# A change to a kernel

A Trainium2 kernel in raw Bass. Each change is traced through the code before it is run; then its result is given, and at the end why.

## The inputs

From the reference program:

~~~python
D_MODEL = 1024
BATCH = 1
SEQ = 256
DEPTH = 1
D_POOL = D_MODEL
POOL_GROUPS = 4
POOL_GROUP_DIM = D_POOL // POOL_GROUPS
POOL_WINDOWS = (2, 4, 8, 16)
D_MLSTM = D_MODEL
MLSTM_HEADS = 4
HEAD_DIM = D_MLSTM // MLSTM_HEADS
N_DIRS = 2
CONV_WIDTH = 5
CHUNK = 128
N_BRANCHES = 2
EPS = 1e-6
NEG_INIT = -1e30
SPLIT_SIZES = (D_POOL, D_POOL, D_MLSTM, D_MLSTM, D_MLSTM, D_MLSTM, D_MLSTM,
               2 * N_DIRS * MLSTM_HEADS, D_MODEL, D_MODEL)
D_IN = 2 * D_POOL + 5 * D_MLSTM + 2 * N_DIRS * MLSTM_HEADS + N_BRANCHES * D_MODEL
DEPTH_2 = 2
NORM_EPS = 1e-6
ROPE_THETA = 10000.0
Q_BLOCK = 128
A_HEADS = 8
A_HEAD_DIM = 64
IDX_HEADS = 8
IDX_DIM = 64
DSA_TOPK_MAX = 256
B_HEADS = 8
B_HEAD_DIM = 64
MOBA_BLOCK = 256
MOBA_TOPK = 3
MOBA_Q_CHUNK = 16
EVEN_IN_COLS = int(sum(EVEN_COLS))
EVEN_SPLITS = tuple(int(c) for c in np.cumsum(EVEN_COLS)[:-1])
EVEN_OUT_COLS = A_HEADS * A_HEAD_DIM + B_HEADS * B_HEAD_DIM
C_HEADS = 16
C_NOPE = 64
C_ROPE = 32
C_V = 64
def setup_inputs(seed=0):
    out = dict(first_inputs(seed))
    for name, value in second_inputs(seed + 1).items():
        if name != "x":
            out[name + "_2"] = value
    return out
def setup_inputs(seed=0):
    import zlib
    import numpy as np
    out = dict(_drawn_inputs(seed))
    spreads = {}
    factors = {'conv_qk_b': 6.537,
     'b_igate': 8.0,
     'attn_norm_2': 3.763,
     'ffn_norm_2': 8.0,
     'final_norm_2': 2.863,
     'mla_q_norm_2': 8.0,
     'mla_kv_norm_2': 8.0,
     'peer_w_q_2': 3.795,
     'peer_sub_keys_2': 3.802,
     'peer_u_2': 4.185,
     'peer_v_2': 3.783}
    for name, (base, spread) in spreads.items():
        noise = np.random.default_rng([zlib.crc32(name.encode()), seed]).standard_normal(out[name].shape)
        drawn = base * np.exp(spread * noise) if base else spread * noise
        out[name] = __import__('jax').numpy.asarray(drawn.astype(out[name].dtype))
    for name, factor in factors.items():
        out[name] = (out[name] * factor).astype(out[name].dtype)
    return out
~~~

## The kernel

This version passes the check below. Parts that the changes do not touch are left out, as marked.

~~~python
from contextlib import ExitStack
import numpy as np
import concourse.bass as bass
from concourse import mybir
F32 = mybir.dt.float32
F32R = mybir.dt.float32r
F16 = mybir.dt.float16
B16 = mybir.dt.bfloat16
I32 = mybir.dt.int32
U32 = mybir.dt.uint32
ALU = mybir.AluOpType
ACT = mybir.ActivationFunctionType
AX = mybir.AxisListType
P = 128
S = 256
NT = S // P
D = 1024
KT = D // P
EPS = 1e-6
DMA = 16
NEG = -1e30
GONE = -3e38
HEADS = 4
HD = D // HEADS
# ... lines 25 to 29 left out
CHUNK = 512
SECTIONS = ("q", "k", "u_a", "z_a", "o", "z_b", "g_a", "g_b")
SEC = {n: i for i, n in enumerate(SECTIONS)}
NSEC = len(SECTIONS)
# ... lines 34 to 38 left out
ROPED = NPAIR * P
EV_VA, EV_VB, EV_IW = ROPED, ROPED + HDIM, ROPED + HDIM + BH * HDIM
EV_COLS = EV_IW + IH
# ... lines 42 to 44 left out
MLA_COLS = MLA_CHUNKS * MLA_CHUNK
# ... lines 46 to 48 left out
SLOTS = 4
# ... lines 50 to 81 left out
FIRST = {}
for _m, _item in enumerate(TILES):
    FIRST.setdefault(_item[0], _m)
def build(nc, ins, out):
    with ExitStack() as ctx:
# ... lines 87 to 89 left out
        def sem(name):
            return ctx.enter_context(nc.semaphore(name))
# ... lines 92 to 104 left out
        def carver():
            at = arena_at
            def carve(name, shape, dt=F32, stack=None):
                nonlocal at
                start = at
                at = start + -(-int(np.prod(shape[1:])) * (2 if dt in (F16, B16) else 4) // 32) * 32
# ... lines 111 to 114 left out
        g = {
            "carver": carver, "rounded": rounded, "sem": sem,
            "bank": ctx.enter_context(nc.psum_tensor("bank", [P, 8, 512], F32)),
# ... lines 118 to 122 left out
            "u_parts": rounded("u_parts", [P, 2, KT, S], h_at + LINE // 2 * 4),
# ... lines 124 to 130 stand in the diff
        }
        g["a_lo"], g["a_hi"] = (g["a_parts"][:, part, :, :] for part in range(2))
# ... lines 133 to 145 left out
        last = last_norm(nc, g, ins, out)
# ... lines 147 to 164 left out
def const(g, name, rows=P):
    a = CST[name]
    width = {"ident": P, "causal": SC, "freq64": 32, "freq32": 16, "iota": NKEYS}[name]
    return g["cst"][0:rows, a:a + width]
# ... lines 169 to 183 left out
def round_tile(nc, act, g, m):
    if m < len(TILES):
        slot, width = m % SLOTS, TILES[m][2]
        act.wait_ge(g["ring_loaded"][slot], DMA * (m // SLOTS + 1))
        if m >= SLOTS:
            act.wait_ge(g["used"], m - SLOTS + 1)
        nc.scalar.activation(g["tile_hi"][:, slot, 0:width], g["ring"][:, slot, 0:width], ACT.Copy).then_inc(g["hi_done"], 1)
def rest_tile(nc, dve, g, m):
    if m < len(TILES):
        slot, width = m % SLOTS, TILES[m][2]
        dve.wait_ge(g["hi_done"], m + 1)
        nc.vector.tensor_tensor(g["tile_lo"][:, slot, 0:width], g["ring"][:, slot, 0:width],
                                g["tile_hi"][:, slot, 0:width].bitcast(F32), ALU.subtract).then_inc(g["lo_done"], 1)
# ... lines 197 to 201 left out
        last = three_products(nc, out, g["tile_hi"][:, m % SLOTS, :], g["tile_lo"][:, m % SLOTS, :], hi[:, k, :], lo[:, k, :],
                              k, k == 0, k == KT - 1)
    last.then_inc(g["used"], 1)
def rows_product(nc, pe, g, m, sums, operands, chunks, half=None, ready=None):
    slot = m % SLOTS
    pe.wait_ge(g["lo_done"], m + 1)
    for i, (hi, lo, start, stop) in enumerate(operands):
        for c, cols in enumerate(chunks[i]):
            if ready is not None:
                ready(c)
            for t in range(NT):
                last = three_products(nc, sums(c, t, cols), hi, lo, g["tile_hi"][:, slot, cols], g["tile_lo"][:, slot, cols],
                                      t, start, stop)
                if half is not None and i == len(operands) - 1 and c < len(chunks[i]) - 1 and t == NT - 1:
                    last.then_inc(half, 1)
    last.then_inc(g["used"], 1)
def turn_columns(nc, g, pe, source, k, bank_at, turned):
    for t in range(NT):
        last = nc.tensor.transpose(g["bank"][:, bank_at, t * P:(t + 1) * P], source(t, k), const(g, "ident"))
    last.then_inc(turned, 1)
def turned_hi(nc, g, act, dst, k, bank_at, gain, turned, done):
    act.wait_ge(turned, k + 1)
    nc.scalar.activation(dst[:, k, :], g["bank"][:, bank_at, 0:S], ACT.Copy, scale=gain(k)).then_inc(done, 1)
def turned_lo(nc, g, dve, dst, hi, k, bank_at, gain, hi_done, done):
    dve.wait_ge(hi_done, k + 1)
    nc.vector.scalar_tensor_tensor(out=dst[:, k, :], in0=g["bank"][:, bank_at, 0:S], scalar=gain(k),
                                   in1=hi[:, k, :].bitcast(F32), op0=ALU.mult, op1=ALU.subtract).then_inc(done, 1)
def inverse_root(nc, dve, step, quarter, half_root, out):
    nc.vector.reciprocal(out, half_root).then_inc(step, 1)
    dve.wait_ge(step, 1)
# ... lines 232 to 246 left out
def first_layer(nc, g, ins):
    sb = g["sb"] = g["carver"]()
    sem, bank, x, wbuf = g["sem"], g["bank"], g["x"], g["wbuf"]
    with ExitStack() as own:
        proj_at = sb.at()
        proj = sb("proj", [P, NSEC * KT, S], stack=own)
# ... lines 253 to 260 left out
        n_hi, n_lo, n_parts = g["a_hi"], g["a_lo"], g["a_parts"]
# ... lines 262 to 283 left out
            return wbuf[:, buffer_of(half), 0:KT * CHUNK]
# ... lines 285 to 291 stand in the diff
            for dst, name in ((gate_w[:, :, :], "gate_w"), (freq_pos[:, :], "positions")):
                sp.dma_start(dst, ins[name]).then_inc(early_loaded, DMA)
            for half in range(2):
                sp.dma_start(in_buffer(half), ins["w_in"][:, half, :]).then_inc(g["in_loaded"][half], DMA)
        def later_loads(sp):
            for dst, name in ((rcount[:, :, :], "rcount"), (pick[:, :, :], "pick"),
                              (masks[:, :, :, :], "masks"), (mix[:, :, :, :], "pool_mix")):
                sp.dma_start(dst, ins[name]).then_inc(small_loaded, DMA)
            sp.dma_start(row_post[:, :], ins["rows"][ROW_POST:ROW_POST + 1, :].to_broadcast([P, D])).then_inc(small_loaded, DMA)
        EARLY, SMALL = 2 * DMA, 5 * DMA
        xn = pooled[:, :, :].rearrange("p a (b c) -> p (a b c)", c=S).rearrange("p (t d) -> p t d", t=NT)
        square_sum, quarter, half_root, rstd = norm_buffers(sb, "n0")
        square_done, std_done, scale_done, xn_done, x_turned, gate_parts = (
            sem(f"n0_{n}") for n in ("square_done", "std_done", "scale_done", "xn_done", "turned", "gate_parts"))
        pre_gain = lambda k: vec(g, "norm_pre", k)
        PIECE, SLOTS_IN = 4 * P, 4
        PIECES = 2 * KT
# ... lines 309 to 317 left out
        n_hi_done, n_lo_done, in_hi_done, in_lo_done, piece_done, bank_free, low_kept = (
            sem(n) for n in ("n_hi_done", "n_lo_done", "in_hi_done", "in_lo_done", "piece_done", "bank_free", "low_kept"))
# ... lines 320 to 335 left out
        with nc.Block() as block:
            @block.sync
            def _(sp):
# ... lines 339 to 347 left out
                for c in range(2):
                    sp.wait_ge(in_lo_done, PIECES * NSEC - KT * (1 - c))
                    sp.dma_start(in_buffer(c), ins["w_v"][:, c, :]).then_inc(g["in_loaded"][c], DMA)
                sp.wait_ge(in_lo_done, ALL)
                for m in range(SLOTS):
                    load_tile(sp, g, ins, m)
            @block.tensor
            def _(pe):
                pe.wait_ge(g["cst_loaded"], DMA)
                pe.wait_ge(xn_done, NT)
                def turn_xn(k):
                    turn_columns(nc, g, pe, lambda t, k: xn[:, t, k * P:(k + 1) * P], k, k % 4, x_turned)
                for k in range(4):
                    turn_xn(k)
                pe.wait_ge(gate_parts, 2)
                for k in range(KT):
                    pe.wait_ge(n_lo_done, k + 1)
                    for n, (w, part) in enumerate(((gate_hi, n_hi), (gate_hi, n_lo), (gate_lo, n_hi))):
# ... lines 366 to 403 left out
            def _(act):
# ... lines 405 to 415 stand in the diff
                for k in range(KT):
                    turned_hi(nc, g, act, n_hi, k, k % 4, pre_gain, x_turned, n_hi_done)
                def rounded(source, slot):
                    src, like = source
                    nc.scalar.activation(like(in_hi[:, slot, :]), src, ACT.Copy).then_inc(in_hi_done, 1)
                def behind(i, j):
                    act.wait_ge(piece_done, PIECES * i + j + 1)
                    ahead = (j + SLOTS_IN) % PIECES
                    if j in (KT - SLOTS_IN, PIECES - SLOTS_IN):
                        act.wait_ge(g["in_loaded"][ahead // KT], DMA * (i + 1 + (j + SLOTS_IN) // PIECES))
# ... lines 426 to 428 left out
                def keep_low(i, b):
                    nc.scalar.activation(proj[:, bass.ds(i * KT + 2 * b, 2), :], bank[:, 2 * (b % 2):2 * (b % 2) + 2, 0:S],
                                         ACT.Copy).then_inc(low_kept, 1)
# ... lines 432 to 509 left out
            def _(dve):
# ... lines 511 to 514 left out
                nc.vector.memset(peak[:, :], 0.0).then_inc(cleared, 1)
                dve.wait_ge(square_done, NT)
# ... lines 517 to 524 stand in the diff
                    turned_lo(nc, g, dve, n_lo, n_hi, k, k % 4, pre_gain, n_hi_done, n_lo_done)
                def rest(source, slot, count):
                    src, like = source
                    dve.wait_ge(in_hi_done, count)
                    nc.vector.tensor_tensor(like(in_lo[:, slot, :]), src, like(in_hi[:, slot, :].bitcast(F32)),
                                            ALU.subtract).then_inc(in_lo_done, 1)
# ... lines 531 to 692 left out
        return mlstm_layer(nc, g, ins, dict(section=section, conv=conv, v_one=v_one, masks=masks,
                                            row_post=row_post, lead_T=lead_T, proj=proj, sig=sig, proj_at=proj_at,
                                            mix_hi=mix_hi, mix_lo=mix_lo, pooled_hi=pooled_hi, pooled_lo=pooled_lo,
                                            pick_hi=pick_hi, peak_hi=peak_hi, peak_lo=peak_lo, v_kept=v_kept))
def mlstm_layer(nc, g, ins, b):
    sb, bank, x = g["sb"], g["bank"], g["x"]
    sem = g["early_sem"]
    section, conv, v_one = b["section"], b["conv"], b["v_one"]
    lead_T, proj = b["lead_T"], b["proj"]
    ident = const(g, "ident")
    NU = 2 * HEADS
    y_a, o_z, sig_a, sig_b = section("z_a"), section("o"), section("g_a"), section("g_b")
    a_hi, a_lo = g["a_hi"], g["a_lo"]
# ... lines 706 to 737 left out
        for grp in range(GROUPS):
# ... lines 739 to 806 left out
    def vector(dve):
# ... lines 808 to 812 left out
        def ya_rest(n):
            dve.wait_ge(s["ya_hi"], n + 1)
            nc.vector.tensor_tensor(two(a_lo, n), two(y_a, n), two(a_hi, n).bitcast(F32), ALU.subtract).then_inc(s["ya_lo"], 1)
        def gate_pool(pair):
            dve.wait_ge(g["used"], M_A + 2 * pair + 2)
            part = two(sig_a, pair)
            nc.vector.tensor_tensor(part, bank[:, 5, :], part, ALU.mult).then_inc(s["pa_kept"], 1)
# ... lines 820 to 829 left out
        def weigh(u):
            dve.wait_ge(s["decay_done"], u + 1)
            dve.wait_ge(s["scores_done"], u // 2 + 1)
            if u >= 2:
                dve.wait_ge(s["num_done"], u - 1)
            nc.vector.scalar_tensor_tensor(out=weighted[u % 2].rearrange("p s t -> p (s t)"), in0=bank[:, 4, :],
                                           scalar=HD ** -0.5, in1=decay[u % 2].rearrange("p s t -> p (s t)"),
                                           op0=ALU.mult, op1=ALU.mult).then_inc(s["weighted_done"], 1)
        def divide(u):
# ... lines 839 to 850 left out
            for t in range(NT):
                dst = heads_out[:, t, h * HD:(h + 1) * HD]
# ... lines 853 to 870 left out
            inverse_root(nc, dve, s["head_inverse"][half], head_sq[:, part], head_root[:, part], head_scale[:, part])
# ... lines 872 to 894 stand in the diff
        nc.vector.tensor_tensor(first, first, head_scale[:, 0:4].rearrange("p (t h) -> p t h", h=2).unsqueeze(3).to_broadcast([P, NT, 2, HD]),
# ... lines 896 to 901 left out
        def scaled_rest(n):
            dve.wait_ge(s["yb_hi"], n + 1)
            nc.vector.tensor_tensor(two(a_lo, n), two(o_z, n), two(a_hi, n).bitcast(F32), ALU.subtract).then_inc(s["yb_lo"], 1)
# ... lines 905 to 927 left out
        def weigh_row(n):
            cols, t = slice(n // NT * CHUNK, (n // NT + 1) * CHUNK), n % NT
            dve.wait_ge(s["out_sq"], n + 1)
            nc.vector.tensor_tensor(y[:, t, cols], bank[:, n, :], b["row_post"][:, cols], ALU.mult).then_inc(s["out_step"], 1)
# ... lines 932 to 938 left out
        def update_rows(cols):
            for t in range(NT):
# ... lines 941 to 954 stand in the diff
                nc.scalar.activation(v_one[:, t, 2 * c:2 * c + 2, 0:HD],
                                     bank[:, 4 + 2 * c + t, :].rearrange("p (h d) -> p h d", d=HD), ACT.Copy).then_inc(b["v_kept"], 1)
        for n in range(KT // 2):
            act.wait_ge(s["ya_done"], 2 * n + 2)
            nc.scalar.activation(two(a_hi, n), two(y_a, n), ACT.Copy).then_inc(s["ya_hi"], 1)
# ... lines 960 to 1053 left out
    bank, ident = g["bank"], const(g, "ident")
# ... lines 1055 to 1099 left out
    bank = g["bank"]
# ... lines 1101 to 1146 left out
    bank = g["bank"]
# ... lines 1148 to 1179 left out
            nc.vector.tensor_tensor(dst, dst, g["bank"][:, 2 * c + t, :], ALU.add).then_inc(x_done, 1)
# ... lines 1181 to 1197 left out
NORM_SEMS = ("turned", "part_hi", "part_lo", "square_done", "std_done", "rstd_step")
# ... lines 1199 to 1214 left out
def even_layer(nc, g, ins):
    sb, sem, bank, x = g["carver"](), g["early_sem"], g["bank"], g["x"]
    causal, ident = const(g, "causal"), const(g, "ident")
    a_hi, a_lo = g["a_hi"], g["a_lo"]
    proj = sb("ev_proj", [P, NT, EV_COLS])
    turned = sb("ev_turned", [P, NT, ROPED])
# ... lines 1221 to 1223 left out
    square_sum, quarter, half_root, rstd = norm_buffers(sb, "ev")
# ... lines 1225 to 1229 left out
    ns = {n: sem("n1_" + n) for n in NORM_SEMS}
# ... lines 1231 to 1233 left out
        sem(n) for n in ("ev_idx_done", "ev_relu_done", "ev_weighed", "ev_select", "ev_mask_done"))
    s = {n: sem("ev_" + n) for n in ATTN_SEMS}
    masks_made = sem("ev_masks_made")
    rows_weighed, rows_quarter = g["rows_weighed"], g["x_quarter_ready"]
    x_ready = g["x_ready"]
    g["x_ready"] = lambda eng, c: eng.wait_ge(s["x_done"], NT * (c + 1))
    gain = lambda k: vec(g, "attn_norm", k)
    M = [FIRST[f"hyb_in{c}"] for c in range(3)]
# ... lines 1242 to 1265 left out
    def tensor(pe):
        def turn_x(k):
            if k == 0:
# ... lines 1269 to 1278 stand in the diff
                for t in range(NT):
                    p = 2 * f + e
                    last = nc.tensor.transpose(bank[:, bank_at, e * S + t * P:e * S + (t + 1) * P],
# ... lines 1282 to 1296 stand in the diff
                        for t in range(NT):
# ... lines 1298 to 1342 left out
        for n, k in enumerate(order):
# ... lines 1344 to 1347 left out
            rows_product(nc, pe, g, M_OUT + n, lambda c, t, cols: bank[:, 2 * c + t, :],
                         [(a_hi[:, k, :], a_lo[:, k, :], n == 0, n == KT - 1)], [[slice(0, CHUNK), slice(CHUNK, D)]],
# ... lines 1350 to 1360 stand in the diff
        for grp in range(3):
            for k in range(KT):
                if grp == 2:
# ... lines 1364 to 1366 left out
            if grp == 0:
                act.wait_ge(ns["rstd_step"], 4)
# ... lines 1369 to 1381 left out
    def keep_fill(act, f, bank_at):
        act.wait_ge(pairs_turned, f + 1)
        nc.scalar.activation(heads_T[:, 2 * f:2 * f + 2, :].rearrange("p a t -> p (a t)"), bank[:, bank_at, :],
# ... lines 1385 to 1395 stand in the diff
        copy = lambda dst, src, scale: nc.vector.tensor_scalar(dst, src, scale, None, ALU.mult)
        count = 0
        def rope_group(grp, t):
# ... lines 1399 to 1401 left out
            dve.wait_ge(kept[t], 2 * (grp + 1))
# ... lines 1403 to 1405 left out
        for grp in range(3):
# ... lines 1407 to 1435 left out
        def between(n):
# ... lines 1437 to 1442 left out
            if n == last:
                dve.wait_ge(select, 1 + 4 * ROUNDS)
                nc.vector.tensor_scalar(score[:, :], score[:, :], GONE, -NEG, ALU.is_equal, ALU.mult).then_inc(mask_done, 1)
                dve.wait_ge(mask_done, 1)
# ... lines 1447 to 1453 stand in the diff
def mla_layer(nc, g, ins):
    sb, sem, bank, x = g["carver"](), g["late_sem"], g["bank"], g["x"]
    causal, ident = const(g, "causal"), const(g, "ident")
    a_hi, a_lo = g["a_hi"], g["a_lo"]
    QT, KVT = QR // P, KVR // P
    HEAD = NOPE + ROPE
    KR = QR + KVR
    proj = sb("mla_proj", [P, NT, MLA_COLS])
# ... lines 1462 to 1468 left out
    square_sum, quarter, half_root, rstd = norm_buffers(sb, "mla")
# ... lines 1470 to 1472 left out
    ns = {n: sem("n3_" + n) for n in NORM_SEMS}
    kept = [sem("mla_kept0"), sem("mla_kept1")]
    lat_turned, lat_hi, lat_lo, lat_square, lat_std, lat_step = (
# ... lines 1476 to 1482 left out
    gain = lambda k: vec(g, "attn_norm", KT + k)
    lat_gain = lambda k: vec(g, "q_norm", k) if k < QT else vec(g, "kv_norm", k - QT)
# ... lines 1485 to 1509 left out
    def up_evict(eng, copy, unit, t):
        eng.wait_ge(g["used"], up_last(unit))
        for dst, sums in up_chunks(unit, t):
            copy(dst, sums, lat_scale[:, 0 if unit < 2 else 1, t:t + 1]).then_inc(up_kept[t], 1)
# ... lines 1514 to 1516 left out
        return 2 * quad
    def turn_next(pe):
        x_ready(pe, 0)
        for k in range(2):
            turn_columns(nc, g, pe, lambda t, k: x[:, t, k * P:(k + 1) * P], k, k % 2, ns["turned"])
    g["turn_next"] = turn_next
    def in_kept(eng, c):
        if c < MLA_CHUNKS - 1:
            eng.wait_ge(in_part, c + 1)
# ... lines 1526 to 1532 left out
    def sync(sp):
        for name in ("mla_in", "mla_uq0", "mla_uq1", "mla_uk", "mla_uv", "mla_out"):
            load_tiles(sp, g, ins, name)
    def tensor(pe):
        def turn_x(k):
            if k % 4 == 0:
                x_ready(pe, k // 4)
            turn_columns(nc, g, pe, lambda t, k: x[:, t, k * P:(k + 1) * P], k, k % 2, ns["turned"])
        def sums_free(c):
            if c == 1:
                x_ready(pe, 1)
        for k in range(KT):
            pe.wait_ge(ns["part_lo"], k + 1)
            rows_product(nc, pe, g, M_IN + k, in_sums, [(a_hi[:, k, :], a_lo[:, k, :], k == 0, k == KT - 1)], [CUTS],
                         in_part if k == KT - 1 else None, sums_free if k == 0 else None)
            if k < KT - 2:
                turn_x(k + 2)
        def turn_latent(k):
            for t in range(NT):
                pe.wait_ge(kept[t], ((k + 1) * P - 1) // MLA_CHUNK + 1)
            turn_columns(nc, g, pe, lambda t, k: proj[:, t, k * P:(k + 1) * P], k, k % 4, lat_turned)
        for k in range(4):
            turn_latent(k)
        for t in range(NT):
            pe.wait_ge(kept[t], MLA_CHUNKS)
        def part(k, first, last):
            return a_hi[:, k, :], a_lo[:, k, :], k == first, k == last
        for k in range(QT):
            pe.wait_ge(lat_lo, k + 1)
# ... lines 1562 to 1580 left out
        for f in range(CH):
            if f >= 4:
                pe.wait_ge(pairs_kept[f % 2], (f - 4) // 2 + 1)
            for i in range(2):
                for t in range(NT):
                    source = keys[:, t, f, :] if i else q[:, t, f * HEAD:(f + 1) * HEAD]
# ... lines 1587 to 1603 left out
        for k in range(KT):
# ... lines 1605 to 1608 left out
            rows_product(nc, pe, g, M_OUT + k, lambda c, t, cols: bank[:, 2 * c + t, :],
                         [(a_hi[:, k, :], a_lo[:, k, :], k == 0, k == KT - 1)], [HALVES], s["half_done"] if k == KT - 1 else None)
    def scalar(act):
        copy = lambda dst, src, scale: nc.scalar.activation(dst, src, ACT.Copy, scale=scale)
        for k in range(KT):
            turned_hi(nc, g, act, a_hi, k, k % 2, gain, ns["turned"], ns["part_hi"])
            if k == 1:
                g["act_keeps_sums"]()
            if k >= 1:
                round_tile(nc, act, g, M_IN + k - 2 + SLOTS)
            if k == 3:
                squares_scalar(nc, g, act, ns, x_ready, junk, square_sum)
            if k == 5:
                root_scalar(nc, act, ns, quarter[:, :], half_root[:, :])
        round_tile(nc, act, g, M_IN + KT - 2 + SLOTS)
        act.wait_ge(ns["rstd_step"], 4)
        for c in range(MLA_CHUNKS):
            in_kept(act, c)
            copy(proj[:, 0, CUTS[c]], in_sums(c, 0, None), rstd[:, 0:1]).then_inc(kept[0], 1)
        for k in range(KT):
            turned_hi(nc, g, act, a_hi, k, k % 4, lat_gain, lat_turned, lat_hi)
            if k >= 3:
                round_tile(nc, act, g, M_UP + k)
            if k == 3:
                for t in range(NT):
                    act.wait_ge(kept[t], MLA_CHUNKS)
# ... lines 1635 to 1650 left out
        for k in range(KT):
            round_tile(nc, act, g, M_OUT + k + SLOTS)
    def vector(dve):
        copy = lambda dst, src, scale: nc.vector.tensor_scalar(dst, src, scale, None, ALU.mult)
        for k in range(KT):
            turned_lo(nc, g, dve, a_lo, a_hi, k, k % 2, gain, ns["part_hi"], ns["part_lo"])
            if k == 0:
                g["dve_keeps_sums"]()
            if k >= 1:
                if k == 1:
                    rest_tile(nc, dve, g, M_IN + SLOTS - 2)
                rest_tile(nc, dve, g, M_IN + k - 2 + SLOTS)
            if k == 5:
                root_vector(nc, dve, ns, square_sum[:, :], quarter[:, :], half_root[:, :], rstd[:, :])
        rest_tile(nc, dve, g, M_IN + KT - 2 + SLOTS)
        for c in range(MLA_CHUNKS):
            in_kept(dve, c)
            copy(proj[:, 1, CUTS[c]], in_sums(c, 1, None), rstd[:, 1:2]).then_inc(kept[1], 1)
        count = 0
        for k in range(KT):
            turned_lo(nc, g, dve, a_lo, a_hi, k, k % 4, lat_gain, lat_hi, lat_lo)
            if k >= 3:
                rest_tile(nc, dve, g, M_UP + k)
            if k == 3:
                for t in range(NT):
# ... lines 1676 to 1712 left out
        def last_rests(f):
            if f in (2, 6, 10):
# ... lines 1715 to 1721 stand in the diff
def expert_layer(nc, g, ins, i):
    sb, bank, x = g["carver"](), g["bank"], g["x"]
    sem = g["sem"] if i == 0 else g["late_sem"]
    ident = const(g, "ident")
    tag = f"e{i}"
    U, V = ins[f"peer_u{i}"], ins[f"peer_v{i}"]
    M_Q, M_U, M_V = FIRST[f"peer_q{i}"], FIRST[f"peer_u{i}"], FIRST[f"peer_v{i}"]
# ... lines 1729 to 1737 left out
    TURN_BANKS = (0, 1, 4, 5)
# ... lines 1739 to 1746 left out
    square_sum, quarter, half_root, rstd = norm_buffers(sb, tag)
# ... lines 1748 to 1750 left out
    xn = flat(24, 32).rearrange("p (t d) -> p t d", t=NT)
    q_hi, q_lo = (g["rounded"](f"{tag}_q_{n}", [P, KT, S], hidden_at + row * S * 4) for n, row in (("hi", 32), ("lo", 40)))
# ... lines 1753 to 1756 left out
    h_lo, h_hi = (g["u_parts"][:, part, :, :] for part in range(2))
    hidden_hi, hidden_lo = g["hidden_hi"], g["hidden_lo"]
    lo_done, hi_done, used = g["lo_done"], g["hi_done"], g["used"]
    gain = lambda k: vec(g, "ffn_norm", i * KT + k)
    keys_loaded = sem(f"{tag}_keys_loaded")
    ns = {n: sem(f"{tag}n_" + n) for n in NORM_SEMS}
    xn_done, xn_turned, h_hi_done, h_lo_done = (sem(f"{tag}_{n}") for n in ("xn_done", "xn_turned", "h_hi_done", "h_lo_done"))
# ... lines 1764 to 1825 left out
    def weigh(dve, half, n, b, weights_done, weighted):
        dve.wait_ge(weights_done, n + 1)
        part = hidden[:, half * HALF:(half + 1) * HALF, bass.ds(GROUP * n, GROUP)]
        nc.vector.scalar_tensor_tensor(out=part, in0=bank[:, 2 + b, 0:GROUP * HALF].rearrange("p (m a) -> p a m", m=GROUP),
                                       scalar=1.0 / WEIGHT_ONE, in1=part, op0=ALU.mult, op1=ALU.mult).then_inc(weighted, 1)
# ... lines 1831 to 1836 left out
    at = 0
# ... lines 1838 to 1851 left out
    def tensor(pe):
        def turn_x(k):
            if k % 4 == 0:
                x_ready(pe, k // 4)
            turn_columns(nc, g, pe, lambda t, k: x[:, t, k * P:(k + 1) * P], k, TURN_BANKS[k % 4], ns["turned"])
        for k in range(4):
            turn_x(k)
        def seed(t):
            for c in range(2):
                nc.tensor.matmul(sums(t, c), ident, x[:, t, c * CHUNK:(c + 1) * CHUNK], start=True, stop=False, skip_group_check=True)
        def turn_normed(first):
            for k in range(first, first + 4):
                turn_columns(nc, g, pe, lambda t, k: xn[:, t, k * P:(k + 1) * P], k, TURN_BANKS[k % 4], xn_turned)
        def parts_ready(k):
            pe.wait_ge(ns["part_lo"], k + 1)
            if k < 4:
                turn_x(k + 4)
        x_ready(pe, 1)
        seed(1)
        for j in range(HALVES):
# ... lines 1872 to 1875 left out
            if j == 6:
                pe.wait_ge(xn_done, NT)
# ... lines 1878 to 1947 left out
                values(r, j, False)
        for j in range(STEP):
            values(ROUNDS - 1, j, j == STEP - 1)
    def scalar(act):
        for k in range(KT):
            turned_hi(nc, g, act, q_hi, k, TURN_BANKS[k % 4], gain, ns["turned"], ns["part_hi"])
        squares_scalar(nc, g, act, ns, x_ready, junk, square_sum)
        root_scalar(nc, act, ns, quarter[:, :], half_root[:, :])
        for j in range(HALVES):
            if j == 7:
                for k in range(4):
                    turned_hi(nc, g, act, h_hi, k, TURN_BANKS[k % 4], gain, xn_turned, h_hi_done)
            if j == 10:
                for k in range(4, KT):
                    turned_hi(nc, g, act, h_hi, k, TURN_BANKS[k % 4], gain, xn_turned, h_hi_done)
            if j % 2:
                act.wait_ge(used, M_Q + j + 1)
                nc.scalar.activation(q_T[:, j - 1:j + 1, :].rearrange("p a t -> p (a t)"), bank[:, 2 + j // 2 % 2, :], ACT.Copy).then_inc(q_kept, 1)
            round_tile(nc, act, g, M_Q + j + SLOTS)
        act.wait_ge(ns["rstd_step"], 4)
        for f in range(1, 8, 2):
            act.wait_ge(sc_done, f + 1)
            nc.scalar.activation(half_scores[:, f // 4, (f % 4) * 4:(f % 4) * 4 + 4, :].rearrange("p j n -> p (j n)"),
                                 bank[:, f % 4, :], ACT.Copy, scale=rstd[:, f // 4:f // 4 + 1]).then_inc(sc_kept[1], 1)
        act.sem_inc(bank_free, 2)
        def rounded_u(r, j):
            slot = (M_U + j) % SLOTS
            act.wait_ge(g["ring_loaded"][slot], DMA * (2 * r + (M_U + j + SLOTS) // SLOTS + 1))
# ... lines 1976 to 2023 left out
        def keep_sums(c):
            v_ready(act, NT * (c + 1))
            nc.scalar.activation(x[:, 1, c * CHUNK:(c + 1) * CHUNK], sums(1, c), ACT.Copy).then_inc(x_done[c], 1)
        if i == 0:
            keep_sums(0)
            g["act_keeps_sums"] = lambda: keep_sums(1)
# ... lines 2030 to 2037 stand in the diff
        for j in range(HALVES - 1):
            if j == 7:
                for k in range(4):
                    turned_lo(nc, g, dve, h_lo, h_hi, k, TURN_BANKS[k % 4], gain, h_hi_done, h_lo_done)
            if j == 10:
                for k in range(4, KT):
                    turned_lo(nc, g, dve, h_lo, h_hi, k, TURN_BANKS[k % 4], gain, h_hi_done, h_lo_done)
            rest_tile(nc, dve, g, M_Q + j + SLOTS)
        for f in range(0, 8, 2):
            dve.wait_ge(sc_done, f + 1)
            nc.vector.tensor_scalar(half_scores[:, f // 4, (f % 4) * 4:(f % 4) * 4 + 4, :].rearrange("p j n -> p (j n)"),
                                    bank[:, f % 4, :], rstd[:, f // 4:f // 4 + 1], None, ALU.mult).then_inc(sc_kept[0], 1)
# ... lines 2050 to 2194 left out
    sb, sem = g["carver"](), g["late_sem"]
# ... lines 2196 to 2202 left out
    gain = sb("f_gain", [P, D])
    root_warm = sb("f_root_warm", [P, 1])
    junk, y = (g["carver"]()(f"f_{n}", [P, NT, D]) for n in ("junk", "y"))
    half_sum, quarter, half_root, rstd = (sb(f"f_{n}", [P, NT, 2] if n == "half_sum" else [P, NT])
                                          for n in ("half_sum", "quarter", "half_root", "rstd"))
# ... lines 2208 to 2238 left out
        def weigh_row(n):
            t, cols = n // 2, slice(n % 2 * CHUNK, (n % 2 + 1) * CHUNK)
            dve.wait_ge(square_done, n + 1)
            nc.vector.tensor_tensor(y[:, t, cols], sums(t, n % 2), gain[:, cols], ALU.mult).then_inc(scaled, 1)
# ... lines 2243 to 2293 left out
    at = {"u_a": 0, "z_a": D, "q": 2 * D, "k": 3 * D, "v": 4 * D, "o": 5 * D, "z_b": 6 * D,
          "g_a": 7 * D + 16, "g_b": 8 * D + 16}
# ... lines 2296 to 2346 left out
    ins = {n: nc.dram_tensor(f"in_{n}", v.shape, mybir.dt.from_np(v.dtype), kind="ExternalInput").ap()
           for n, v in arrays.items()}
# ... lines 2349 to 2352 left out
~~~

## The check

Each version is built for the chip and then run in the instruction-level simulator with its race detector on. The run must end, and the outputs must be finite and agree with the reference within bounds. A version can fail by a data race, a semaphore race, a deadlock, NaN or inf, wrong values, a read of memory that it has not written, or a refusal by the build. The simulator fills memory that was never written with NaN and refuses most reads of bytes that still belong to an earlier tile. The race detector takes semaphore waits and drains, with what follows from them, as order. Queue order serves between TensorE's matmuls and transposes, except in the row-tile case below; on another engine it does not order a compute instruction's write after an earlier compute instruction's read, whatever the distance. It also counts as data races, when nothing orders them, two engines on one PSUM bank and 32-partition quadrant, reads included; two matmuls from different row tiles of one tiling mode into one bank and quadrant; and two Pool instructions in which different Q7 cores both read or both write the same 16 partitions, the cores being counted from each operand's start partition. A wait on an engine's compute instruction covers its earlier compute instructions. Most reads of SBUF or PSUM bytes last written under another tensor's name are refused, padding included.

## Change 1, to the kernel above

~~~diff
--- before.py
+++ after.py
@@ -124,7 +124,7 @@
             "hidden_hi": rounded("hidden_hi", [P, SLOTS, S], x_at),
             "hidden_lo": rounded("hidden_lo", [P, SLOTS, S], x_at + SLOTS * S * 4),
             "vec": vectors, "cst": cst, "trig": trig,
-            "vec_loaded": sem("vec_loaded"), "cst_loaded": sem("cst_loaded"), "x_loaded": sem("x_loaded"),
+            "vec_loaded": sem("vec_loaded"), "cst_loaded": sem("cst_loaded"), "x_loaded": [sem("x_loaded0"), sem("x_loaded1")],
             "in_loaded": [sem(f"in_loaded{b}") for b in range(2)],
             "ring_loaded": [sem(f"ring_loaded{j}") for j in range(SLOTS)],
             "hi_done": sem("hi_done"), "lo_done": sem("lo_done"), "used": sem("used"),
@@ -285,7 +285,8 @@
         def section(name):
             return proj[:, SEC[name] * KT:(SEC[name] + 1) * KT, :]
         def first_loads(sp):
-            sp.dma_start(x[:, :, :], ins["x"].rearrange("(t p) d -> p t d", p=P)).then_inc(g["x_loaded"], DMA)
+            for t in range(NT):
+                sp.dma_start(x[:, t, :], ins["x"][t * P:(t + 1) * P, :]).then_inc(g["x_loaded"][t], DMA)
             sp.dma_start(g["cst"][:, :], ins["cst"]).then_inc(g["cst_loaded"], DMA)
             for table in ("vec_first", "vec"):
                 sp.dma_start(g[table][:, :], ins[table]).then_inc(g["vec_loaded"], DMA)
@@ -405,11 +406,13 @@
                 act.sem_inc(bank_free, 2)
                 act.wait_ge(std_done, 1)
                 nc.scalar.activation(half_root[:, :], half_root[:, :], ACT.Sqrt).then_inc(std_done, 1)
-                act.wait_ge(g["x_loaded"], DMA)
                 for t in range(NT):
+                    act.wait_ge(g["x_loaded"][t], DMA)
                     nc.scalar.activation(xn[:, t, :], x[:, t, :], ACT.Square, accum_out=square_sum[:, t:t + 1]).then_inc(square_done, 1)
                 act.wait_ge(std_done, 3)
                 nc.scalar.activation(half_root[:, :], quarter[:, :], ACT.Sqrt).then_inc(std_done, 1)
+                act.wait_ge(scale_done, 4)
+                nc.scalar.activation(xn[:, 1, :], x[:, 1, :], ACT.Copy, scale=rstd[:, 1:2]).then_inc(xn_done, 1)
                 act.wait_ge(early_loaded, EARLY)
                 nc.scalar.activation(gate_hi[:, :, :], gate_w[:, :, :], ACT.Copy).then_inc(gate_parts, 1)
                 act.wait_ge(g["vec_loaded"], 2 * DMA)
@@ -517,8 +520,7 @@
                 nc.vector.tensor_scalar(quarter[:, :], square_sum[:, :], 0.25 / D, 0.25 * EPS, ALU.mult, ALU.add).then_inc(std_done, 1)
                 dve.wait_ge(std_done, 4)
                 inverse_root(nc, dve, scale_done, quarter[:, :], half_root[:, :], rstd[:, :])
-                for t in range(NT):
-                    nc.vector.tensor_scalar(xn[:, t, :], x[:, t, :], rstd[:, t:t + 1], None, ALU.mult).then_inc(xn_done, 1)
+                nc.vector.tensor_scalar(xn[:, 0, :], x[:, 0, :], rstd[:, 0:1], None, ALU.mult).then_inc(xn_done, 1)
                 dve.wait_ge(gate_parts, 1)
                 nc.vector.tensor_tensor(gate_lo[:, :, :], gate_w[:, :, :], gate_hi[:, :, :].bitcast(F32), ALU.subtract).then_inc(gate_parts, 1)
                 for k in range(KT):
@@ -872,23 +874,28 @@
         for i in range(NU + 2):
             if i == NU + 1:
                 quarters(0)
+            if i == 1:
+                weigh(0)
+                rest_tile(nc, dve, g, 1)
             if i < NU:
                 log_decay(i)
             if i == 0:
-                for m in range(SLOTS):
-                    rest_tile(nc, dve, g, m)
-                    ya_rest(m)
-            if 1 <= i <= NU:
+                rest_tile(nc, dve, g, 0)
+                for n in range(KT // 2):
+                    ya_rest(n)
+            if 2 <= i <= NU:
                 weigh(i - 1)
+            if i in (1, 2):
+                rest_tile(nc, dve, g, i + 1)
             if 2 <= i < NU - 1:
                 rest_tile(nc, dve, g, M_A + i - 2 + SLOTS)
+            if i in (2, 4, 6):
+                gate_pool((i - 2) // 2)
             if 1 <= i <= KT // 2:
                 for k in range(2 * i - 2, 2 * i):
                     gate_heads(k)
             if i >= 2:
                 divide(i - 2)
-            if i in (2, 4, 6):
-                gate_pool((i - 2) // 2)
         inverse(0)
         quarters(1)
         first = heads_out[:, :, 0:2 * HD].rearrange("p t (h d) -> p t h d", d=HD)
@@ -941,14 +948,14 @@
                 nc.vector.scalar_tensor_tensor(out=x[:, t, cols], in0=y[:, t, cols], scalar=out_scale[:, t:t + 1], in1=x[:, t, cols],
                                                op0=ALU.mult, op1=ALU.add).then_inc(s["x_done"], 1)
         def update_last_rows():
+            for n in range(2, 4):
+                weigh_row(n)
             dve.wait_ge(s["out_step"], 2 * NT)
             update_rows(ROW_PARTS[2])
         g["update_last_rows"] = update_last_rows
         dve.wait_ge(s["out_step"], NT)
         for part in range(2):
             update_rows(ROW_PARTS[part])
-        for n in range(2, 4):
-            weigh_row(n)
     def scalar(act):
         for c in range(2):
             for t in range(NT):
@@ -1269,10 +1276,8 @@
                 rows_quarter(pe)
             elif k in (2, 4):
                 x_ready(pe, k // 4)
-            if k == 2:
-                rows_weighed(pe)
-            turn_columns(nc, g, pe, lambda t, k: x[:, t, k * P:(k + 1) * P], k, k % 4, ns["turned"])
-        for k in range(4):
+            turn_columns(nc, g, pe, lambda t, k: x[:, t, k * P:(k + 1) * P], k, k % 2, ns["turned"])
+        for k in range(2):
             turn_x(k)
         def fill(f, bank_at):
             for e in range(2):
@@ -1282,15 +1287,17 @@
                                                turned[:, t, p * P:(p + 1) * P], ident)
             last.then_inc(pairs_turned, 1)
         for grp in range(3):
-            if grp == 2:
+            if grp == 1:
+                rows_weighed(pe)
+            elif grp == 2:
                 for t in range(NT):
                     pe.wait_ge(kept[t], 2)
             for k in range(KT):
                 if grp == 0:
                     pe.wait_ge(ns["part_lo"], k + 1)
                 rows_product(nc, pe, g, M[grp] + k, group_sums(grp), [(a_hi[:, k, :], a_lo[:, k, :], k == 0, k == KT - 1)], [CUTS[grp]])
-                if grp == 0 and k < 4:
-                    turn_x(k + 4)
+                if grp == 0 and k < KT - 2:
+                    turn_x(k + 2)
                 if grp == 2:
                     pe.wait_ge(roped, 2 if k < 4 else 4)
                     if k == 0:
@@ -1350,11 +1357,11 @@
                          s["half_done"] if n == KT - 1 else None)
     def scalar(act):
         for k in range(KT):
-            turned_hi(nc, g, act, a_hi, k, k % 4, gain, ns["turned"], ns["part_hi"])
+            turned_hi(nc, g, act, a_hi, k, k % 2, gain, ns["turned"], ns["part_hi"])
+            if 3 <= k < KT - 1:
+                round_tile(nc, act, g, M[0] + k + 1)
             if k == 3:
                 squares_scalar(nc, g, act, ns, x_ready, junk, square_sum)
-            if k >= 4:
-                round_tile(nc, act, g, M[0] + k)
             if k == 4:
                 root_scalar(nc, act, ns, quarter[:, :], half_root[:, :])
         copy = lambda dst, src, scale: nc.scalar.activation(dst, src, ACT.Copy, scale=scale)
@@ -1385,11 +1392,11 @@
                              ACT.Copy, scale=HDIM ** -0.5 if 2 * f in QUERY_PAIRS else 1.0).then_inc(pairs_kept, 1)
     def vector(dve):
         for k in range(KT):
-            turned_lo(nc, g, dve, a_lo, a_hi, k, k % 4, gain, ns["part_hi"], ns["part_lo"])
+            turned_lo(nc, g, dve, a_lo, a_hi, k, k % 2, gain, ns["part_hi"], ns["part_lo"])
             if k == 1:
                 g["update_last_rows"]()
-            if k >= 3:
-                rest_tile(nc, dve, g, M[0] + k)
+            if 2 <= k < KT - 1:
+                rest_tile(nc, dve, g, M[0] + k + 1)
             if k == 4:
                 root_vector(nc, dve, ns, square_sum[:, :], quarter[:, :], half_root[:, :], rstd[:, :])
         make_masks(nc, g, dve, a, masks_made)
@@ -1447,7 +1454,7 @@
                 nc.vector.scalar_tensor_tensor(out=picked[:, :], in0=score[:, :], scalar=NEG, in1=causal, op0=ALU.add,
                                                op1=ALU.add).then_inc(mask_done, 1)
         attend_vector(nc, g, dve, a, s, None, None, on_act, out_tiles, between)
-        for k in range(KT - 1):
+        for k in range(KT - 2):
             rest_tile(nc, dve, g, M_OUT + k + SLOTS)
         add_residual(nc, g, dve, M_OUT + KT - 1, s["half_done"], s["x_done"])
     return {"sync": sync, "tensor": tensor, "scalar": scalar, "vector": vector}
@@ -1715,7 +1722,7 @@
                 rest_tile(nc, dve, g, up_last(2) - 1 + SLOTS + (f - 2) // 4)
         keep_pairs(nc.vector.tensor_copy, dve, 0, last_rests)
         attend_vector(nc, g, dve, a, s, HEAD ** -0.5, lambda n: causal, on_act, out_tiles, lambda n: None)
-        for k in range(KT - 1):
+        for k in range(KT - 2):
             rest_tile(nc, dve, g, M_OUT + k + SLOTS)
         add_residual(nc, g, dve, M_OUT + KT - 1, s["half_done"], s["x_done"])
     return {"sync": sync, "tensor": tensor, "scalar": scalar, "vector": vector}
@@ -2030,8 +2037,8 @@
     def vector(dve):
         for k in range(KT):
             turned_lo(nc, g, dve, q_lo, q_hi, k, TURN_BANKS[k % 4], gain, ns["part_hi"], ns["part_lo"])
-            if k == 3:
-                rest_tile(nc, dve, g, M_Q + SLOTS - 1)
+            if k in (1, 3):
+                rest_tile(nc, dve, g, M_Q + SLOTS - 2 + k // 2)
         root_vector(nc, dve, ns, square_sum[:, :], quarter[:, :], half_root[:, :], rstd[:, :])
         for t in range(NT):
             nc.vector.tensor_scalar(xn[:, t, :], x[:, t, :], rstd[:, t:t + 1], None, ALU.mult).then_inc(xn_done, 1)
~~~

### Trace

1. Hunks in order.
 - `x_loaded` becomes two semaphores.
 - `x` arrives as two DMAs, one per t.
 - ACT waits per t, and ACT now scales `xn[:, 1, :]`.
 - DVE scales only `xn[:, 0, :]`.
 - mLSTM vector loop: tile rests 0..3 are spread over i=0..2, `weigh(0)` precedes `log_decay(1)`, and `gate_pool` precedes `gate_heads`/`divide`.
 - `weigh_row(2)` and `weigh_row(3)` move into `update_last_rows`.
 - Even layer, PE: turns use banks 0,1, and `rows_weighed` moves to grp 1.
 - Even layer, ACT and DVE: bank index k % 2, with tile rounds and rests one trip earlier.
 - Even and MLA tails: `range(KT - 2)`.
 - Expert DVE: rests at k=1 and k=3.

2. Split load. Each DMA adds 16 to its own semaphore, and ACT waits 16 on `x_loaded[t]` before the Square of row t. The Trainium skill, on DMA, says only the full 16 means all data landed and advises one semaphore per transfer in flight; both hold. DVE reads `x[:, 0, :]` after `dve.wait_ge(square_done, NT)`, and those Squares follow the DMA waits. Another reader of `x_loaded` in left-out lines cannot be judged.

3. `xn` on two engines. Does ACT's new Copy race with the Squares, which also write `xn`? ACT waits `scale_done` 4. DVE raises `scale_done` only after waiting `square_done` 2, so both Squares are complete before either engine rewrites `xn`. The halves are disjoint. Is 4 the end of `inverse_root`? Its tail is left out, but other readers of rstd wait 4 (`act.wait_ge(ns["rstd_step"], 4)`). The scale is a [P,1] SBUF pointer, legal for ACTIVATE.

4. `xn_done` has one increment per engine, total 2, and PE waits NT = 2, so only both together meet it. Can ACT's new wait make a cycle? DVE reaches step 4 needing only `square_done` and `std_done` 4. ACT's second Sqrt precedes the new wait, and DVE's `gate_parts` wait comes after its own scaling. No cycle.

5. mLSTM rests, run by hand.
 - i=0: `log_decay(0)`, rest 0, `ya_rest` 0..3.
 - i=1: `weigh(0)`, rest 1, `log_decay(1)`, rest 2, `gate_heads` 0,1.
 - i=2: `log_decay(2)`, `weigh(1)`, rest 3, rest M_A+4, `gate_pool(0)`, `gate_heads` 2,3, `divide(0)`.
 - i=6: `weigh(5)`, rest M_A+8, `gate_pool(2)`, `divide(4)`.
 - i=8: `weigh(7)`, `divide(6)`.

 Every u in 0..7 is weighed once and in order, and the tiles run 0,1,2,3,M_A+4.. without a repeat, given M_A = 0 as the earlier version's sequence needs.

6. Can this order lock? Rest 1 now sits behind `weigh(0)`, which waits `decay_done` 1 and `scores_done` 1. If PE multiplied tile 1 before the first scores, it would wait on `lo_done` 2 for ever. The PE loop (lines 739 to 806) is left out, so that is unsettled. For `gate_pool(0)`, the wait is `used` ≥ M_A+2, reached by tiles 0 and 1, both rested by i=1. `gate_pool(1)` at i=4 needs four tiles used, and those are rested by i=2. These fit a PE loop of about one tile per unit, but no printed line proves it. ACT's rounds of tiles 0..3 need no `used` wait, so `ya_rest` ahead of rest 1 cannot stall ACT.

7. `weigh_row(2)` and `weigh_row(3)` now run in the even layer. They wait `out_sq` 3 and 4, read banks 2 and 3 and `row_post`, and write `y`. Then `dve.wait_ge(s["out_step"], 2 * NT)` precedes the update, so the read after write on DVE is ordered. Parts 0 and 1 are updated earlier; they need only the first half of `y`, covered by `out_step` NT.

8. Do banks 2 and 3 survive until then? PE before grp 1 now turns only into k % 2. Grp 0's sums cannot share banks 0..3, since the earlier version turned k=4..7 into banks 0..3 amid that accumulation. The grp 1 trip opens with `rows_weighed(pe)`. Banks 0 and 1: `rows_quarter(pe)` waits for part of x, whose update follows `weigh_row` 0 and 1. The collision rule is per bank and quadrant, and these are distinct banks.

9. Could even-layer buffers overwrite `row_post` or `y` in the arena first? Before `update_last_rows`, DVE has only done `turned_lo` 0 and 1, into `a_lo`. ACT writes `a_hi` and a tile slot, then `squares_scalar` takes `x_ready`. Its body is left out, but a full-row sum needs the last columns of x, whose `x_done` follows the weighing.

10. Even-layer turns. PE turns 0 and 1, then trip k waits `part_lo` k+1, multiplies, and turns k+2 into bank k % 2. k=0: `part_lo` 1 means ACT and DVE have read bank 0, since DVE's read follows `part_hi`; turn 2 is safe. k=3: turn 5 into bank 1 after `part_lo` 4. k=5: turn 7, the last, into bank 1 after `part_lo` 6. k=6 and 7 do not turn. `part_lo` 8 at k=7 frees both banks for grp 1.

11. Is there a cycle through `x_ready`? Turn 4 (k=2) waits x's second half, produced by DVE after `turned_lo(1)`, which needs only turns 0 and 1. PE's k=2 needs `part_lo` 3, after the update, which waits nothing from PE's even work. This runs through.

12. Tile parts. ACT rounds M[0]+4..7 at k=3..6, and DVE rests M[0]+3..7 at k=2..6: the same sets as before. ACT k=3 waits `used` M[0]+1 (product 0, done before turn 2). ACT k=6 waits `used` M[0]+4 (product 3), and turn 6 follows product 4. DVE k=4 rests M[0]+5 after ACT's round at k=4, which precedes `root_scalar`; `root_vector` follows on DVE. Nothing crosses.

13. Tails. Even and MLA rest M_OUT+4..M_OUT+9, that is through M_Q+1. The expert rests M_Q+2 at k=1 (4-2+0) and M_Q+3 at k=3 (4-2+1), then continues at M_Q+4. MLA's ACT printed loop rounds through M_OUT+11 = M_Q+3. The even loop's rounds are left out, but the expert starts at M_Q+4 in both versions. PE's product M_Q needs only `lo_done` M_Q+1.

14. Weighing. No printed line yields a race, a missing producer or a skipped tile. The open point is step 6, the unseen PE order around tile 1 and the scores; a fault there would be a deadlock. The riskiest new access is the late read of banks 2 and 3 in `weigh_row`, closed by `rows_weighed(pe)` at grp 1 together with k % 2. The forecast is a pass.

Verdict before the run: it passes the check (chance of passing: 79 in 100).

### Result

The version passed the check. It also gave the right result on a Trainium2 chip.

## Why change 1 passed

A near version failed with a data race:

~~~text
PsumBankConflict: PSUM bank conflict (core 0): Activation READ(bank) and the earlier PE WRITE(bank) both use PSUM bank 0, partitions 0-31, and nothing orders them: the earlier instruction is PE instruction #1768 and engine Activation is only synchronized with PE instructions through #1766.
Prior Instruction I-3203 :  PE Matmult out=[dt.float32@bank_set+384:[[4096, 128], [1, 128]]] in=[dt.float32@cst_set:[[688, 128], [1, 128]], dt.float32@x_tok_set+1152:[[2048, 128], [1, 128]]] start_tensor_calc=True stop_tensor_calc=True is_transpose=True tile_size=(128, 128) tile_position=(0, 0)  update:S[n1_turned]++1
[cut]
~~~

From that version to this one (the hunks that bear on the fault; 16 others are left out):

~~~diff
--- before.py
+++ after.py
@@ -216,16 +216,14 @@
                     last.then_inc(half, 1)
     last.then_inc(g["used"], 1)
-def turned_at(g, at):
-    return g["bank"][:, at // 2, at % 2 * S:(at % 2 + 1) * S]
 def turn_columns(nc, g, pe, source, k, bank_at, turned):
     for t in range(NT):
-        last = nc.tensor.transpose(turned_at(g, bank_at)[:, t * P:(t + 1) * P], source(t, k), const(g, "ident"))
+        last = nc.tensor.transpose(g["bank"][:, bank_at, t * P:(t + 1) * P], source(t, k), const(g, "ident"))
     last.then_inc(turned, 1)
 def turned_hi(nc, g, act, dst, k, bank_at, gain, turned, done):
     act.wait_ge(turned, k + 1)
-    nc.scalar.activation(dst[:, k, :], turned_at(g, bank_at), ACT.Copy, scale=gain(k)).then_inc(done, 1)
+    nc.scalar.activation(dst[:, k, :], g["bank"][:, bank_at, 0:S], ACT.Copy, scale=gain(k)).then_inc(done, 1)
 def turned_lo(nc, g, dve, dst, hi, k, bank_at, gain, hi_done, done):
     dve.wait_ge(hi_done, k + 1)
-    nc.vector.scalar_tensor_tensor(out=dst[:, k, :], in0=turned_at(g, bank_at), scalar=gain(k),
+    nc.vector.scalar_tensor_tensor(out=dst[:, k, :], in0=g["bank"][:, bank_at, 0:S], scalar=gain(k),
                                    in1=hi[:, k, :].bitcast(F32), op0=ALU.mult, op1=ALU.subtract).then_inc(done, 1)
 def inverse_root(nc, dve, step, quarter, half_root, out):
@@ -1279,6 +1277,6 @@
             elif k in (2, 4):
                 x_ready(pe, k // 4)
-            turn_columns(nc, g, pe, lambda t, k: x[:, t, k * P:(k + 1) * P], k, k % 4, ns["turned"])
-        for k in range(4):
+            turn_columns(nc, g, pe, lambda t, k: x[:, t, k * P:(k + 1) * P], k, k % 2, ns["turned"])
+        for k in range(2):
             turn_x(k)
         def fill(f, bank_at):
@@ -1299,6 +1297,6 @@
                     pe.wait_ge(ns["part_lo"], k + 1)
                 rows_product(nc, pe, g, M[grp] + k, group_sums(grp), [(a_hi[:, k, :], a_lo[:, k, :], k == 0, k == KT - 1)], [CUTS[grp]])
-                if grp == 0 and k < 4:
-                    turn_x(k + 4)
+                if grp == 0 and k < KT - 2:
+                    turn_x(k + 2)
                 if grp == 2:
                     pe.wait_ge(roped, 2 if k < 4 else 4)
@@ -1360,9 +1358,9 @@
     def scalar(act):
         for k in range(KT):
-            turned_hi(nc, g, act, a_hi, k, k % 4, gain, ns["turned"], ns["part_hi"])
+            turned_hi(nc, g, act, a_hi, k, k % 2, gain, ns["turned"], ns["part_hi"])
+            if 3 <= k < KT - 1:
+                round_tile(nc, act, g, M[0] + k + 1)
             if k == 3:
                 squares_scalar(nc, g, act, ns, x_ready, junk, square_sum)
-            if k >= 4:
-                round_tile(nc, act, g, M[0] + k)
             if k == 4:
                 root_scalar(nc, act, ns, quarter[:, :], half_root[:, :])
@@ -1395,9 +1393,9 @@
     def vector(dve):
         for k in range(KT):
-            turned_lo(nc, g, dve, a_lo, a_hi, k, k % 4, gain, ns["part_hi"], ns["part_lo"])
+            turned_lo(nc, g, dve, a_lo, a_hi, k, k % 2, gain, ns["part_hi"], ns["part_lo"])
             if k == 1:
                 g["update_last_rows"]()
-            if k >= 3:
-                rest_tile(nc, dve, g, M[0] + k)
+            if 2 <= k < KT - 1:
+                rest_tile(nc, dve, g, M[0] + k + 1)
             if k == 4:
                 root_vector(nc, dve, ns, square_sum[:, :], quarter[:, :], half_root[:, :], rstd[:, :])
~~~

The place likeliest to break is the even layer's turns through two banks while ACT and DVE drain them. `turn_columns` writes `g["bank"][:, bank_at, t * P:(t + 1) * P]` with `bank_at` = `k % 2`. When `turned` reaches 1, ACT reads bank 0 while PE may write turn 1, which goes to bank 1. The next turn into bank 0 is `turn_x(k + 2)` at k = 0, after `pe.wait_ge(ns["part_lo"], k + 1)`; DVE raises `part_lo` after waiting on ACT's `part_hi`, so both readers are finished.

The near version put two turns in one bank: `turned_at` with `at // 2` sends turns 0 and 1 to bank 0 at columns 0 and 256. The message's write fits turn 1, t = 1: `bank_set+384` is 256 + 128, and `x_tok_set+1152` is 1024 + 128. ACT was ordered only through #1766, which fits turn 0's second transpose, the one that raises `n1_turned`. The Activation is not named; likely it is `turned_hi` for k = 0.

The deciding rule is the PSUM page's: two engines on one bank and quadrant collide even at disjoint columns. The checker's message enforces the same.

The trace in hindsight. Step 5's line for i = 6 leaves out `log_decay(6)`, which changes none of its counts. Step 10 decided it: its run of turns 2, 5 and 7 against `part_lo` 1, 4 and 6 recounts correctly, and with step 8's bank rule it covers the near fault, though it never asks about two turns inside one bank. Step 6 stayed open on the left-out PE loop; the pass settles that no deadlock arises there. Steps 8 (`rows_quarter`, `group_sums`), 9 (`squares_scalar`), 3 (the end of `inverse_root`) and 7 (`ROW_PARTS`) rested on left-out lines or inference, and the pass bears them out.

To carry over. When PE transposes are packed into fewer PSUM banks, check for each reader released by one turn's semaphore that every later turn not yet held behind a wait for that reader goes to another bank, since disjoint columns of one bank and quadrant still collide.
